# A change to a kernel

A Trainium2 kernel in raw Bass. Each change is traced through the code before it is run; then its result is given, and at the end why.

## The inputs

From the reference program:

~~~python
D_MODEL = 2048
BATCH = 1
SEQ = 256
DEPTH = 1
CHUNK = 64
EPS = 1e-6
POOL_WIDTH = 1024
POOL_WINDOWS = (2, 4, 8, 16)
N_POOL_GROUPS = 4
POOL_GROUP = POOL_WIDTH // N_POOL_GROUPS
N_Q_HEADS = 16
N_KV_HEADS = 4
HEAD_DIM = 64
ATTN_WIDTH = N_Q_HEADS * HEAD_DIM
KV_WIDTH = N_KV_HEADS * HEAD_DIM
WINDOW = 128
WINDOW_CHUNKS = WINDOW // CHUNK
CONV_WIDTH = 1024
CONV_KERNEL = 31
N_BRANCHES = 3
IN_SPLITS = (POOL_WIDTH, POOL_WIDTH, ATTN_WIDTH, KV_WIDTH, KV_WIDTH, ATTN_WIDTH,
             CONV_WIDTH, CONV_WIDTH, CONV_WIDTH, N_BRANCHES * D_MODEL)
IN_WIDTH = 2 * POOL_WIDTH + 2 * ATTN_WIDTH + 2 * KV_WIDTH + 3 * CONV_WIDTH + N_BRANCHES * D_MODEL
kernel_name = "hybrid_pool_swa_conformer_parallel"
_drawn_inputs = setup_inputs
def setup_inputs(seed: int = 0) -> dict:
    key = jax.random.key(seed)
    ks = jax.random.split(key, 20)
    f32 = jnp.float32
    def nrm(k, shape, scale):
        return jax.random.normal(k, shape, f32) * scale
    L, D = DEPTH, D_MODEL
    return {
        "x": nrm(ks[0], (BATCH, SEQ, D), 1.0),
        "c": nrm(ks[1], (BATCH, D), 1.0),
        "norm_g": 1.0 + nrm(ks[2], (L, D), 0.05),
        "w_ada": nrm(ks[3], (L, D, 3 * D), 0.5 * D ** -0.5),
        "b_ada": nrm(ks[4], (L, 3 * D), 0.01),
        "w_in": nrm(ks[5], (L, D, IN_WIDTH), D ** -0.5),
        "pool_w": nrm(ks[6], (L, N_POOL_GROUPS, POOL_GROUP, POOL_GROUP), POOL_GROUP ** -0.5),
        "pool_scale": 1.0 + nrm(ks[7], (L, POOL_WIDTH), 0.1),
        "attn_sink": nrm(ks[8], (L, N_Q_HEADS), 1.0),
        "conv_dw": nrm(ks[9], (L, CONV_KERNEL, CONV_WIDTH), CONV_KERNEL ** -0.5),
        "conv_dw_b": nrm(ks[10], (L, CONV_WIDTH), 0.01),
        "conv_ln_g": 1.0 + nrm(ks[11], (L, CONV_WIDTH), 0.05),
        "conv_ln_b": nrm(ks[12], (L, CONV_WIDTH), 0.01),
        "conv_pw": nrm(ks[13], (L, CONV_WIDTH, CONV_WIDTH), CONV_WIDTH ** -0.5),
        "w_branch_pool": nrm(ks[14], (L, POOL_WIDTH, D), POOL_WIDTH ** -0.5),
        "w_branch_attn": nrm(ks[15], (L, ATTN_WIDTH, D), ATTN_WIDTH ** -0.5),
        "w_branch_conv": nrm(ks[16], (L, CONV_WIDTH, D), CONV_WIDTH ** -0.5),
        "w_out": nrm(ks[17], (L, D, D), D ** -0.5),
        "final_g": 1.0 + nrm(ks[18], (D,), 0.05),
    }
def setup_inputs(seed=0):
    import zlib
    import numpy as np
    out = dict(_drawn_inputs(seed))
    spreads = {}
    factors = {'norm_g': 6.072,
     'b_ada': 8.0,
     'pool_scale': 5.814,
     'attn_sink': 8.0,
     'conv_dw_b': 64.0,
     'conv_ln_g': 49.522,
     'conv_ln_b': 200.0}
    for name, (base, spread) in spreads.items():
        noise = np.random.default_rng([zlib.crc32(name.encode()), seed]).standard_normal(out[name].shape)
        drawn = base * np.exp(spread * noise) if base else spread * noise
        out[name] = __import__('jax').numpy.asarray(drawn.astype(out[name].dtype))
    for name, factor in factors.items():
        out[name] = (out[name] * factor).astype(out[name].dtype)
    return out
~~~

## The kernel

This version passes the check below. Parts that the changes do not touch are left out, as marked.

~~~python
import concourse.bass as bass
from concourse import mybir
from contextlib import ExitStack
P = 128
D_MODEL, SEQ = 2048, 256
TH = SEQ // P
KT = D_MODEL // P
COLS = 512
PK = 4
RING = 4
EPS = 1e-6
BRANCH = 1024
BT = BRANCH // P
TAPS = 31
HEADS, KV_HEADS, HEAD_DIM = 16, 4, 64
GROUP = HEADS // KV_HEADS
CHUNK = 64
WINDOWS = (2, 4, 8, 16)
PAD = 16
SLOT = TAPS - 1 + SEQ
COL_POOL_U, COL_POOL_Z, COL_Q, COL_KV, COL_ATTN_Z = 0, 1024, 2048, 3072, 3584
COL_CONV_A, COL_CONV_B, COL_CONV_Z, COL_GATES = 4608, 5632, 6656, 7680
MASKED = -1e30
V_NORM_G, V_B_ADA, V_POOL_SCALE, V_DW_B, V_LN_G, V_LN_B, V_ROWS = 0, 16, 64, 72, 80, 88, 96
CHUNKS = [("a0", 4), ("b0", 4), ("a1", 4), ("b1", 4), ("u0", 4), ("u1", 4), ("zp0", 4), ("zp1", 4),
# ... lines 26 to 30 left out
OPEN = ("a0", "b0", "a1", "b1", "u0", "u1", "zp0")
QUARTERS = 4
WIDTH = len(OPEN)
OPENING = WIDTH * QUARTERS
STAY = 2
NUM, CHUNK_OF, END = {}, {}, {}
_m, _n = 0, 0
for _name, _pieces in CHUNKS:
    for _i in range(_pieces):
# ... lines 40 to 44 left out
        NUM[_name] = _n
        _n += 1
M_END = _m
LOADS = []
for _i in range(4):
    LOADS += [("shift", 0, _i), ("scale", 0, _i)]
for _k in range(QUARTERS):
    for _j in range(WIDTH):
        LOADS += [("weights", WIDTH * _k + _j, 0)]
        if _k + 1 < QUARTERS and 2 <= _j < 6:
            LOADS += [("shift", _k + 1, _j - 2), ("scale", _k + 1, _j - 2)]
GATE_AFTER = (112, 113, 115, 116, 118, 119, 121, 122, 124, 125, 127, 128, 130, 131, 133, 134)
# ... lines 57 to 60 left out
LOAD_OF = {load: g for g, load in enumerate(LOADS)}
RAWS = 6
SLOT_OF, BEFORE = [], []
# ... lines 64 to 69 left out
def load_of(m):
    return LOAD_OF["weights", m, 0]
def landed(g):
    return 16 * sum(s == SLOT_OF[g] for s in SLOT_OF[:g + 1])
def shifts(g):
    return sum(load[0] == "shift" for load in LOADS[:g + 1])
def raws(g):
    return g + 1 - shifts(g)
TAPS_AT = {m: 4 for m in range(26, 88)}
QUAD = 32
def program(nc, a, out):
    F32 = mybir.dt.float32
    F32R = mybir.dt.float32r
    ALU = mybir.AluOpType
    ACT = mybir.ActivationFunctionType
    AX = mybir.AxisListType.X
    HALF = D_MODEL // 2
    base = 16512
    KB = 1024
    def at(name, shape, dt, offset):
        return nc.alloc_sbuf_tensor_at(name, shape, dt, offset=base + offset)
    act_h = at("act_h", [P, KT, SEQ], F32R, 0)
    act_l = at("act_l", [P, KT, SEQ], F32R, 16 * KB)
    wh = at("wh", [P, RING, PK, COLS], F32R, 32 * KB)
    wl = at("wl", [P, RING, PK, COLS], F32R, 64 * KB)
    raw = [at(f"raw{s}", [P, PK, COLS], F32, offset * KB) for s, offset in enumerate((96, 104, 112, 120, 128, 184))]
    square_out = at("square_out", [P, D_MODEL], F32, 144 * KB)
    h_tmp = at("h_tmp", [P, PK, SEQ], F32, 136 * KB)
    x_chan = at("x_chan", [P, KT, SEQ], F32, 144 * KB)
    x_tok = at("x_tok", [P, TH, D_MODEL], F32, 160 * KB)
    ada_sums = at("ada_sums", [P, COLS], F32, 176 * KB)
    shift_rows = at("shift_rows", [P, COLS], F32, 178 * KB)
# ... lines 102 to 138 left out
    ident = at("ident", [P, P], F32, 200 * KB)
    ones = at("ones", [P, P], F32, 200 * KB + 512)
    vec = at("vec", [P, V_ROWS], F32, 201 * KB)
# ... lines 142 to 145 left out
    small = at("small", [P, 128], F32, 201 * KB + 6016)
# ... lines 147 to 153 left out
    mod_scale = small[:, 52:56]
    mod_shift = small[:, 56:60]
# ... lines 156 to 162 left out
    out_sum = small[:, 90:92]
    x_var = small[:, 92:94]
    newton = small[:, 94:96]
    pick = small[:, 96:97]
    ctx = ExitStack()
    with ctx:
        def bank(name, shape):
            return ctx.enter_context(nc.psum_tensor(name, shape, F32))
        def sem(name):
            return ctx.enter_context(nc.semaphore(name))
        acc = [bank("acc_even", [P, TH, COLS]), bank("acc_odd", [P, TH, COLS])]
        pa = bank("side_a", [P, 2 * COLS])
        pb = bank("side_b", [P, 2 * COLS])
        pa_tok = pa[:, :].rearrange("p (h c) -> p h c", h=TH)
        pb_tok = pb[:, :].rearrange("p (h c) -> p h c", h=TH)
        x_loaded, vec_loaded, tap_loaded = sem("x_loaded"), sem("vec_loaded"), sem("tap_loaded")
        c_loaded, sink_loaded, pool_w_loaded = sem("c_loaded"), sem("sink_loaded"), sem("pool_w_loaded")
        gate_b_loaded, x_res_loaded, final_loaded = sem("gate_b_loaded"), sem("x_res_loaded"), sem("final_loaded")
        stored = sem("stored")
        loaded = [sem(f"loaded_{s}") for s in range(RAWS)]
        high_done = sem("high_done")
        raw_done = sem("raw_done")
        shift_done = sem("shift_done")
        used = sem("used")
        acc_free = [sem("acc_even_free"), sem("acc_odd_free")]
        pool_chain, dve_chain = sem("pool_chain"), sem("dve_chain")
        ident_ready, consts_ready, pads_ready = sem("ident_ready"), sem("consts_ready"), sem("pads_ready")
        counts_ready = sem("counts_ready")
        vec_t, vec_ready, c_ready = sem("vec_transposed"), sem("vec_ready"), sem("c_ready")
        c_spread, pick_ready = sem("c_spread"), sem("pick_ready")
        part_copied, part_added, part_done = sem("part_copied"), sem("part_added"), sem("part_done")
        part_silu = sem("part_silu")
        var_ready, root_ready = sem("var_ready"), sem("root_ready")
        x_squared, x_scaled = sem("x_squared"), sem("x_scaled")
        x_t, x_copied = sem("x_transposed"), sem("x_copied")
        shift_copied = sem("shift_copied")
        mod_t, mod_ready = sem("mod_transposed"), sem("mod_ready")
        h_full, h_high, h_ready = sem("h_full"), sem("h_high"), sem("h_ready")
# ... lines 201 to 226 left out
        x_rows = a["x"][0].rearrange("(h p) n -> p h n", p=P)
        out_rows = out[0].rearrange("(h p) n -> p h n", p=P)
        SOURCE = {"a0": (w_in, COL_CONV_A), "a1": (w_in, COL_CONV_A + COLS), "b0": (w_in, COL_CONV_B),
# ... lines 230 to 242 left out
        def freed(name):
            return acc_free[NUM[name] % 2], NUM[name] // 2 + 1
        def sums_of(name):
            return acc[NUM[name] % 2] if name in NUM else pa_tok
        PARTS = WIDTH - STAY
        part_banks = [pa[:, 0:COLS], pa[:, COLS:2 * COLS], pb[:, COLS:2 * COLS]]
        def part_turn(m, h):
            return 2 * (PARTS * (m // WIDTH) + m % WIDTH - STAY) + h
        def x_side(b):
            return acc[b % 2][:, :, :].rearrange("p h (t s) -> p (h t) s", s=SEQ)
        UNITS = 2 * KV_HEADS
        PAIRS = GROUP // 2
        def unit_pair(u):
            return u // 4
        def unit_heads(u):
            for n in range(GROUP):
                j = n // PAIRS
                yield n, j, 2 * unit_pair(u) + j, PAIRS * (u // 2 % 2) + n % PAIRS
        def score_step(u):
            return 71 + 2 * u
        @block.sync
        def _(sp):
            sp.dma_start(c_in, a["c"][0].rearrange("(p k) -> p k", k=KT)).then_inc(c_loaded, 16)
            sp.dma_start(x_tok[:, :, :], x_rows).then_inc(x_loaded, 16)
            for g, (kind, q, i) in enumerate(LOADS):
                before = BEFORE[g]
                if before >= 0 and LOADS[before][0] == "shift":
                    sp.wait_ge(shift_done, shifts(before))
                elif before >= 0:
                    sp.wait_ge(raw_done, raws(before))
                if kind == "weights":
                    name, piece, _ = CHUNK_OF[q]
                    w, col = SOURCE[name]
                    k0 = PK * piece
                else:
                    w, k0 = w_ada, PK * i
                    col = COLS * q + {"shift": 0, "scale": D_MODEL, "gate": 2 * D_MODEL}[kind]
                sp.dma_start(raw[SLOT_OF[g]][:, :, :], w[:, k0:k0 + PK, col:col + COLS]).then_inc(loaded[SLOT_OF[g]], 16)
            for h in range(TH):
                sp.wait_ge(out_ready, h + 1)
                sp.dma_start(out_rows[:, h, 0:HALF], x_res[:, h, 0:HALF]).then_inc(stored, 16)
            sp.wait_ge(stored, 16 * 2 * TH)
        @block.gpsimd
        def _(pool):
            count = [0]
            def chained(ins):
                count[0] += 1
                ins.then_inc(pool_chain, 1)
                pool.wait_ge(pool_chain, count[0])
            chained(nc.gpsimd.memset(ident[:, :], 0.0))
            nc.gpsimd.affine_select(out=ident[:, :], in_=ident[:, :], compare_op=ALU.not_equal, fill=1.0,
                                    base=0, pattern=[[-1, P]], channel_multiplier=1).then_inc(ident_ready, 1)
            for row, name, rows in ((V_NORM_G, "norm_g", 16), (V_B_ADA, "b_ada", 48),
                                    (V_POOL_SCALE, "pool_scale", 8), (V_DW_B, "conv_dw_b", 8),
                                    (V_LN_G, "conv_ln_g", 8), (V_LN_B, "conv_ln_b", 8)):
                pool.dma_start(vec_rows[row:row + rows, :], a[name][0].rearrange("(r p) -> r p", p=P)
                               ).then_inc(vec_loaded, 16)
            tap_view = a["conv_dw"][0].rearrange("k (t c) -> (k t) c", c=P)
            for i in range(2):
                pool.dma_start(tap_rows[0:124, i, :], tap_view[124 * i:124 * (i + 1), :]).then_inc(tap_loaded, 16)
            pool.dma_start(sinks, a["attn_sink"][0, :].partition_broadcast(P)).then_inc(sink_loaded, 16)
            nc.gpsimd.iota(inv_count[:, 3, :], pattern=[[1, PAD]], base=1, channel_multiplier=0,
                           allow_small_or_imprecise_dtypes=True).then_inc(counts_ready, 1)
            nc.gpsimd.memset(ones[:, :], 1.0)
            chained(nc.gpsimd.memset(mask[:, :], 0.0))
            nc.gpsimd.memset(mask[0:CHUNK, CHUNK:P], MASKED)
            nc.gpsimd.memset(mask[0:CHUNK, P + 3 * CHUNK:P + 4 * CHUNK], MASKED)
            nc.gpsimd.memset(mask[CHUNK:P, P:P + CHUNK], MASKED).then_inc(consts_ready, 1)
            pool.wait_ge(x_t, 4)
            pool.dma_start(pool_w[:, :, :, :], a["pool_w"][0].rearrange("g (k p) n -> p g k n", p=P)
                           ).then_inc(pool_w_loaded, 16)
            pool.wait_ge(h_ready, 4)
            nc.gpsimd.memset(conv_slots[:, 2:BT + 2, 0:TAPS - 1], 0.0)
            nc.gpsimd.memset(pool_in[:, :, 0:PAD], 0.0).then_inc(pads_ready, 1)
            pool.wait_ge(used, END["pw1"])
            pool.dma_start(x_res[:, :, :], x_rows).then_inc(x_res_loaded, 16)
            pool.dma_start(final_rows[:, :], a["final_g"].partition_broadcast(P)).then_inc(final_loaded, 16)
            pool.wait_ge(y_t, 6)
            pool.dma_start(gate_rows[:, :], a["b_ada"][0, 2 * D_MODEL:3 * D_MODEL].partition_broadcast(P)
                           ).then_inc(gate_b_loaded, 16)
        @block.scalar
        def _(act):
            def split(m):
                if m < M_END:
                    g = load_of(m)
                    act.wait_ge(loaded[SLOT_OF[g]], landed(g))
                    if m >= RING:
                        act.wait_ge(used, m - RING + 1)
                    nc.scalar.activation(wh[:, m % RING], raw[SLOT_OF[g]][:, :, :], ACT.Copy).then_inc(high_done, 1)
            def evacuate(name, dst, func):
                act.wait_ge(used, END[name])
                nc.scalar.activation(dst, sums_of(name)[:, :, :], func).then_inc(acc_free[NUM[name] % 2], 1)
            def spread(dst, src, ready, count, signal):
                act.wait_ge(ready, count)
                nc.scalar.activation(dst, src, ACT.Copy).then_inc(signal, 1)
            def by_tiles(bank_):
                return bank_[:, :].rearrange("p (t s) -> p t s", t=4)
            act.wait_ge(c_loaded, 16)
            nc.scalar.activation(c_act, c_in, ACT.Silu).then_inc(c_ready, 1)
            act.wait_ge(x_loaded, 16)
            for h in range(TH):
                if h:
                    act.wait_ge(x_squared, h)
                nc.scalar.activation(square_out[:, :], x_tok[:, h, :], ACT.Square,
                                     accum_out=x_sum[:, h:h + 1]).then_inc(x_squared, 1)
# ... lines 348 to 350 left out
                spread(x_chan[:, 4 * b:4 * b + 4, :], x_side(b), x_t, b + 1, x_copied)
            def copy_shift(q):
                spread(shift_rows[:, :], pb[:, 0:COLS], shift_done, 4 * (q + 1), shift_copied)
            def modulate(q):
                act.wait_ge(mod_ready, q + 1)
                if q:
                    act.wait_ge(h_ready, q)
                for t in range(PK):
                    last = nc.scalar.activation(h_tmp[:, t, :], x_chan[:, PK * q + t, :], ACT.Identity,
                                                scale=mod_scale[:, t:t + 1], bias=mod_shift[:, t:t + 1])
                last.then_inc(h_full, 1)
                act.wait_ge(h_full, q + 1)
                nc.scalar.activation(act_h[:, PK * q:PK * q + PK, :], h_tmp[:, :, :], ACT.Copy).then_inc(h_high, 1)
            def keep(m):
                act.wait_ge(used, m + 1)
                for h in range(TH):
                    nc.scalar.activation(part[CHUNK_OF[m][0]][:, h, :], part_banks[part_turn(m, h) % 3], ACT.Copy
                                         ).then_inc(part_copied, 1)
            copy_shift(0)
            split(0)
            modulate(0)
            for k in range(QUARTERS - 1):
                m = WIDTH * k
                split(m + 1)
# ... lines 375 to 391 left out
            def softmax_exp(u):
                width = P * (u % 2 + 1)
                act.wait_ge(max_ready, u + 1)
                for g in range(GROUP):
                    cols = slice(g * width, (g + 1) * width)
                    nc.scalar.activation(probs[:, cols], probs[:, cols], ACT.Exp, bias=neg_max[:, g:g + 1],
                                         accum_out=denom[:, g:g + 1])
                nc.scalar.activation(sink_exp, sink_exp, ACT.Exp).then_inc(exp_done, 1)
            def copy_probs(u):
                width = COLS * (u % 2 + 1)
                act.wait_ge(probs_td, u + 1)
                nc.scalar.activation(probs_t[:, :, :].rearrange("p k c -> p (k c)")[:, 0:width],
                                     pb[:, 0:width], ACT.Copy).then_inc(probs_copied, 1)
            def take_q(i):
                name = f"q{i}"
                act.wait_ge(used, END[name])
                for h in range(TH):
                    last = nc.scalar.activation(
                        q_tok[:, h, :].rearrange("p (g k d) -> p k g d", k=2, g=GROUP),
                        sums_of(name)[:, h, :].rearrange("p (k g d) -> p k g d", k=2, g=GROUP), ACT.Copy)
                last.then_inc(acc_free[NUM[name] % 2], 1)
            def gate_sigmoid(name, buffer, merges):
                if merges:
                    act.wait_ge(merged_ready, merges)
                evacuate(name, gate_sig[buffer][:, :, :], ACT.Sigmoid)
            def square_result(j, h, ready):
                act.wait_ge(res_ready, ready)
                if j or h:
                    act.wait_ge(res_squared, TH * j + h)
                nc.scalar.activation(square_dump, x_res[:, h, bass.ts(j, COLS)], ACT.Square,
                                     accum_out=out_sums[:, 4 * h + j:4 * h + j + 1]).then_inc(res_squared, 1)
# ... lines 423 to 526 left out
        def _(dve):
            count = [0]
            def chained(ins):
                count[0] += 1
                ins.then_inc(dve_chain, 1)
                dve.wait_ge(dve_chain, count[0])
            def split(m):
                if m < M_END:
                    dve.wait_ge(high_done, m + 1)
                    nc.vector.tensor_tensor(wl[:, m % RING], raw[SLOT_OF[load_of(m)]][:, :, :],
                                            wh[:, m % RING].bitcast(F32), ALU.subtract).then_inc(raw_done, 1)
            def low_halves(number, dst_h, dst_l, src):
                dve.wait_ge(y_high, number)
                nc.vector.tensor_tensor(dst_l, src[:, :].rearrange("p (t s) -> p t s", t=4),
                                        dst_h.bitcast(F32), ALU.subtract).then_inc(y_ready, 1)
            def inverse_root(root, var, tmp, number):
                dve.wait_ge(root_ready, number)
                chained(nc.vector.reciprocal(root, root))
                chained(nc.vector.scalar_tensor_tensor(tmp, root, -0.5, root, ALU.mult, ALU.mult))
                chained(nc.vector.tensor_tensor(tmp, tmp, var, ALU.mult))
                chained(nc.vector.scalar_tensor_tensor(root, tmp, 1.5, root, ALU.add, ALU.mult))
            def vectors():
                dve.wait_ge(vec_t, 1)
                nc.vector.tensor_copy(vec[:, :], pa[:, 0:V_ROWS])
                nc.vector.tensor_copy(taps[:, :].rearrange("p (i r) -> p i r", i=2),
                                      pa[:, 128:640].rearrange("p (i r) -> p i r", i=2)[:, :, 0:124]
                                      ).then_inc(vec_ready, 1)
                dve.wait_ge(vec_ready, 1)
                scale_b = vec[:, V_B_ADA + KT:V_B_ADA + 2 * KT]
                chained(nc.vector.tensor_scalar(scale_b, scale_b, 1.0, None, ALU.add))
            def scale_piece(q, i):
                g = LOAD_OF["scale", q, i]
                if q and i == 0:
                    dve.wait_ge(mod_t, q)
                dve.wait_ge(loaded[SLOT_OF[g]], landed(g))
                if i:
                    dve.wait_ge(raw_done, raws(LOAD_OF["scale", q, i - 1]))
                for t in range(PK):
                    src, column = raw[SLOT_OF[g]][:, t, :], c_act[:, PK * i + t:PK * i + t + 1]
                    if i == 0 and t == 0:
                        last = nc.vector.tensor_scalar(ada_sums[:, :], src, column, None, ALU.mult)
                    else:
                        last = nc.vector.scalar_tensor_tensor(ada_sums[:, :], src, column, ada_sums[:, :],
                                                              ALU.mult, ALU.add)
                    if t < PK - 1:
                        chained(last)
                last.then_inc(raw_done, 1)
            def modulation_columns(q):
                k = PK * q
                dve.wait_ge(mod_t, q + 1)
                if q:
                    dve.wait_ge(h_high, q)
                chained(nc.vector.tensor_tensor(mod_scale, pb[:, PK:2 * PK], vec[:, V_B_ADA + KT + k:V_B_ADA + KT + k + 4],
                                                ALU.add))
                nc.vector.tensor_tensor(mod_shift, pb[:, 0:PK], vec[:, V_B_ADA + k:V_B_ADA + k + 4], ALU.add)
                nc.vector.tensor_tensor(mod_scale, mod_scale, vec[:, V_NORM_G + k:V_NORM_G + k + 4], ALU.mult
                                        ).then_inc(mod_ready, 1)
            def hidden_low(q):
                dve.wait_ge(h_high, q + 1)
                nc.vector.tensor_tensor(act_l[:, PK * q:PK * q + PK, :], h_tmp[:, :, :],
                                        act_h[:, PK * q:PK * q + PK, :].bitcast(F32), ALU.subtract).then_inc(h_ready, 1)
            def add_part(m):
                total = part[CHUNK_OF[m][0]]
                dve.wait_ge(used, m + 1)
                dve.wait_ge(part_copied, 2 * PARTS)
                for h in range(TH):
                    nc.vector.tensor_tensor(total[:, h, :], part_banks[part_turn(m, h) % 3], total[:, h, :], ALU.add
                                            ).then_inc(part_added, 1)
            def last_part(name):
                total = part[name][:, :, :]
                dve.wait_ge(used, END[name])
                dve.wait_ge(part_added, 4 * PARTS)
                ins = nc.vector.tensor_tensor(total, sums_of(name)[:, :, :], total, ALU.add)
                if name in NUM:
                    ins.then_inc(acc_free[NUM[name] % 2], 1)
                    dve.wait_ge(*freed(name))
                    nc.vector.engine_nop().then_inc(part_done, 1)
                else:
                    ins.then_inc(part_done, 1)
            dve.wait_ge(c_ready, 1)
            nc.vector.tensor_copy(c_wide[:, :, :], c_act.unsqueeze(2).broadcast_to([P, KT, QUAD])).then_inc(c_spread, 1)
            dve.wait_ge(ident_ready, 1)
            nc.vector.tensor_reduce(pick, ident[:, :].rearrange("p (a b) -> p b a", b=QUAD)[:, 0:1, :], AX, ALU.add
                                    ).then_inc(pick_ready, 1)
            scale_piece(0, 0)
            dve.wait_ge(x_squared, 2)
            nc.vector.tensor_scalar(x_var, x_sum, 1.0 / D_MODEL, EPS, ALU.mult, ALU.add).then_inc(var_ready, 1)
            dve.wait_ge(var_ready, 1)
            inverse_root(x_rstd, x_var, newton, 1)
            for h in range(TH):
                last = nc.vector.tensor_scalar(x_tok[:, h, :], x_tok[:, h, :], x_rstd[:, h:h + 1], None, ALU.mult)
            last.then_inc(x_scaled, 1)
            scale_piece(0, 1)
            vectors()
            scale_piece(0, 2)
            dve.wait_ge(counts_ready, 1)
            for g in range(4):
                chained(nc.vector.tensor_scalar(inv_count[:, g, :], inv_count[:, 3, :], float(WINDOWS[g]), None, ALU.min))
            chained(nc.vector.reciprocal(inv_count[:, :, :], inv_count[:, :, :]))
            scale_piece(0, 3)
            modulation_columns(0)
            split(0)
            hidden_low(0)
            for k in range(QUARTERS - 1):
                m = WIDTH * k
                split(m + 1)
# ... lines 633 to 694 left out
            def pool_gated(i):
                half = zs_pool[:, :, bass.ts(i, COLS)]
                dve.wait_ge(pool_mm, i + 1)
                if i:
                    dve.wait_ge(*freed("zp1"))
                else:
                    dve.wait_ge(part_silu, 2)
                nc.vector.tensor_tensor(half, (pb_tok, pa_tok)[i], pool_silu[i][:, :, :], ALU.mult
                                        ).then_inc(pool_z_used, 1)
# ... lines 704 to 726 left out
            def denominators(u):
                dve.wait_ge(exp_done, u + 1)
                chained(nc.vector.tensor_tensor(denom, denom, sink_exp, ALU.add))
                nc.vector.reciprocal(inv_den, denom).then_inc(denom_ready, 1)
            def attend(u):
                h = u % 2
                dve.wait_ge(pv_done, u + 1)
                dve.wait_ge(denom_ready, u + 1)
                dve.wait_ge(*freed(f"za{unit_pair(u)}"))
                for n, _, hkv, g in unit_heads(u):
                    z = zs_attn[:, h, bass.ts(hkv * GROUP + g, HEAD_DIM)]
                    last = nc.vector.scalar_tensor_tensor(z, pb[:, bass.ts(n, HEAD_DIM)], inv_den[:, n:n + 1], z,
                                                          ALU.mult, ALU.mult)
                last.then_inc(attn_ready, 1)
# ... lines 741 to 773 left out
            def residual(j):
                name, cols = f"o{j}", bass.ts(j, COLS)
                dve.wait_ge(used, END[name])
                if j:
                    dve.wait_ge(res_ready, j)
                nc.vector.tensor_tensor(out_tmp[:, :, :], sums_of(name)[:, :, :],
                                        gate_rows[:, cols].unsqueeze(1).broadcast_to([P, TH, COLS]), ALU.mult
                                        ).then_inc(acc_free[NUM[name] % 2], 1)
                dve.wait_ge(*freed(name))
                nc.vector.tensor_tensor(x_res[:, :, cols], x_res[:, :, cols], out_tmp[:, :, :], ALU.add
                                        ).then_inc(res_ready, 1)
            def scale_result(j):
                cols = bass.ts(j, COLS)
                if j == 0:
                    dve.wait_ge(final_loaded, 16)
                dve.wait_ge(res_squared, TH * (j + 1))
                nc.vector.tensor_tensor(x_res[:, :, cols], x_res[:, :, cols],
                                        final_rows[:, cols].unsqueeze(1).broadcast_to([P, TH, COLS]), ALU.mult)
# ... lines 792 to 911 left out
        def _(pe):
            def products(lhs_h, lhs_l, k, slot, i, sums, h, begin, end):
                tokens = slice(P * h, P * (h + 1))
                xh, xl = lhs_h[:, k, tokens], lhs_l[:, k, tokens]
                nc.tensor.matmul(sums, xh, wh[:, slot, i, :], start=begin, stop=False)
                nc.tensor.matmul(sums, xh, wl[:, slot, i, :], start=False, stop=False)
                return nc.tensor.matmul(sums, xl, wh[:, slot, i, :], start=False, stop=end)
            def piece(lhs_h, lhs_l, k0, m, sums, first, last):
                pe.wait_ge(raw_done, raws(load_of(m)))
                for i in range(PK):
                    for h in range(TH):
                        ins = products(lhs_h, lhs_l, k0 + i, m % RING, i, sums[:, h, :], h,
                                       first and i == 0, last and i == PK - 1)
                ins.then_inc(used, 1)
            def transpose4(dst, src, ready):
                for t in range(4):
                    for h in range(TH):
                        ins = nc.tensor.transpose(dst[:, SEQ * t + P * h:SEQ * t + P * (h + 1)],
                                                  src(h, t), ident[:, :])
                ins.then_inc(ready, 1)
            def block_of(buf, col=0):
                return lambda h, t: buf[:, h, col + P * t:col + P * (t + 1)]
            def shift_piece(q, i):
                g = LOAD_OF["shift", q, i]
                pe.wait_ge(loaded[SLOT_OF[g]], landed(g))
                if q and i == 0:
                    pe.wait_ge(mod_ready, q)
                for t in range(PK):
                    rows = slice(QUAD * t, QUAD * (t + 1))
                    ins = nc.tensor.matmul(pb[rows, 0:COLS], c_wide[:, PK * i + t, :], raw[SLOT_OF[g]][:, t, :],
                                           start=(i == 0), stop=(i == 3), tile_position=(0, QUAD * t))
                ins.then_inc(shift_done, 1)
            def modulation(q):
                pe.wait_ge(shift_copied, q + 1)
                pe.wait_ge(pick_ready, 1)
                for t in range(PK):
                    nc.tensor.matmul(pb[:, t:t + 1], shift_rows[:, P * t:P * (t + 1)], pick, start=True, stop=True)
                pe.wait_ge(raw_done, raws(LOAD_OF["scale", q, 3]))
                pe.wait_ge(consts_ready, 1)
                for t in range(PK):
                    ins = nc.tensor.matmul(pb[:, PK + t:PK + t + 1], ada_sums[:, P * t:P * (t + 1)], ones[:, 0:1],
                                           start=True, stop=True)
                ins.then_inc(mod_t, 1)
            def halves(m):
                pe.wait_ge(raw_done, raws(load_of(m)))
                for h in range(TH):
                    turn = part_turn(m, h)
                    if 3 <= turn < 3 + 2 * PARTS:
                        pe.wait_ge(part_copied, turn - 2)
                    elif turn >= 3:
                        pe.wait_ge(part_added, turn - 2 - 2 * PARTS)
                    for i in range(PK):
                        ins = products(act_h, act_l, PK * (m // WIDTH) + i, m % RING, i, part_banks[turn % 3], h,
                                       i == 0, i == PK - 1)
                ins.then_inc(used, 1)
            pe.wait_ge(c_spread, 1)
            shift_piece(0, 0)
            shift_piece(0, 1)
            pe.wait_ge(ident_ready, 1)
            pe.wait_ge(x_scaled, 1)
            for b in range(4):
                if b >= 2:
                    pe.wait_ge(x_copied, b - 1)
                dst = x_side(b)
                for t in range(4):
                    for h in range(TH):
                        ins = nc.tensor.transpose(dst[:, t, P * h:P * (h + 1)],
                                                  x_tok[:, h, COLS * b + P * t:COLS * b + P * (t + 1)], ident[:, :])
                ins.then_inc(x_t, 1)
            pe.wait_ge(vec_loaded, 16 * 6)
            pe.wait_ge(tap_loaded, 16 * 2)
            nc.tensor.transpose(pa[:, 0:V_ROWS], vec_rows[0:V_ROWS, :], ident[0:V_ROWS, 0:V_ROWS])
            nc.tensor.transpose(pa[:, 128:252], tap_rows[0:124, 0, :], ident[0:124, 0:124])
            nc.tensor.transpose(pa[:, 384:508], tap_rows[0:124, 1, :], ident[0:124, 0:124]).then_inc(vec_t, 1)
            shift_piece(0, 2)
            shift_piece(0, 3)
            modulation(0)
            pe.wait_ge(x_copied, 4)
            pe.wait_ge(vec_ready, 1)
            for k in range(QUARTERS - 1):
                pe.wait_ge(h_ready, k + 1)
                for j in range(WIDTH):
                    m = WIDTH * k + j
                    if j < STAY:
                        piece(act_h, act_l, PK * k, m, sums_of(OPEN[j]), k == 0, False)
                    else:
                        halves(m)
                    if 1 <= j < 5:
                        shift_piece(k + 1, j - 1)
                    if j == 5:
                        modulation(k + 1)
            pe.wait_ge(h_ready, QUARTERS)
            def pool_mix(i):
                pe.wait_ge(mixed_ready, i + 1)
                pe.wait_ge(pool_w_loaded, 16)
                pe.wait_ge(u_copied, i + 1)
                dst = (pb, pa)[i]
                for h in range(TH):
                    for gg in range(2):
                        g = 2 * i + gg
                        for k in range(2):
                            lo = PAD + P * h
                            ins = nc.tensor.matmul(dst[:, COLS * h + SEQ * gg:COLS * h + SEQ * (gg + 1)],
                                                   pool_in[:, 2 * g + k, lo:lo + P], pool_w[:, g, k, :],
                                                   start=(k == 0), stop=(k == 1))
                ins.then_inc(pool_mm, 1)
            def unit_scores(u):
                h = u % 2
                width = P * (h + 1)
                if u:
                    pe.wait_ge(scores_read, u)
                pe.wait_ge(q_copied, 1 + min(u, 1))
                pe.wait_ge(k_copied, 1)
                for n, j, hkv, g in sorted(unit_heads(u), key=lambda head: (head[3], head[1])):
                    rows = slice(HEAD_DIM * j, HEAD_DIM * (j + 1))
                    ins = nc.tensor.matmul(pa[:, SEQ * n:SEQ * n + width], q_chan[rows, unit_pair(u), g, P * h:P * (h + 1)],
                                           k_chan[rows, unit_pair(u), 0:width], start=True, stop=True)
                ins.then_inc(scores_done, 1)
            def unit_transpose(u):
                h = u % 2
                width = P * (h + 1)
                pe.wait_ge(exp_done, u + 1)
                if u:
                    pe.wait_ge(attn_ready, u)
                for kt in range(h + 1):
                    for g in range(GROUP):
                        ins = nc.tensor.transpose(pb[:, COLS * kt + P * g:COLS * kt + P * (g + 1)],
                                                  probs[:, g * width + P * kt:g * width + P * (kt + 1)], ident[:, :])
                ins.then_inc(probs_td, 1)
            def unit_values(u):
                h = u % 2
                pe.wait_ge(probs_copied, u + 1)
                for n, _, hkv, _ in unit_heads(u):
                    for kt in range(h + 1):
                        ins = nc.tensor.matmul(pb[:, HEAD_DIM * n:HEAD_DIM * (n + 1)],
                                               probs_t[:, kt, P * n:P * (n + 1)],
                                               kv_tok[:, kt, SEQ + HEAD_DIM * hkv:SEQ + HEAD_DIM * (hkv + 1)],
                                               start=(kt == 0), stop=(kt == h))
                ins.then_inc(pv_done, 1)
            def column_sums(dst, ready):
                nc.tensor.matmul(dst, ones[:, :], ln_stat[:, :], start=True, stop=True).then_inc(ready, 1)
# ... lines 1053 to 1169 left out
_INPUTS = ["x", "c", "norm_g", "w_ada", "b_ada", "w_in", "pool_w", "pool_scale", "attn_sink", "conv_dw",
           "conv_dw_b", "conv_ln_g", "conv_ln_b", "conv_pw", "w_branch_pool", "w_branch_attn",
           "w_branch_conv", "w_out", "final_g"]
def kernel(**inputs):
# ... lines 1174 to 1178 left out
    for name in _INPUTS:
        array = np.ascontiguousarray(inputs[name])
        arrays[f"in_{name}"] = array
        args[name] = nc.dram_tensor(f"in_{name}", array.shape, mybir.dt.from_np(array.dtype),
                                    kind="ExternalInput").ap()
    out = nc.dram_tensor("out", (1, SEQ, D_MODEL), mybir.dt.float32, kind="ExternalOutput").ap()
# ... lines 1185 to 1188 left out
~~~

## The check

Each version is built for the chip and then run in the instruction-level simulator with its race detector on. The run must end, and the outputs must be finite and agree with the reference within bounds. A version can fail by a data race, a semaphore race, a deadlock, NaN or inf, wrong values, a read of memory that it has not written, or a refusal by the build. The simulator fills memory that was never written with NaN and refuses most reads of bytes that still belong to an earlier tile.

## Change 1, to the kernel above

~~~diff
--- before.py
+++ after.py
@@ -45,9 +45,7 @@
         NUM[_name] = _n
         _n += 1
 M_END = _m
-LOADS = []
-for _i in range(4):
-    LOADS += [("shift", 0, _i), ("scale", 0, _i)]
+LOADS = [(_kind, 0, _i) for _kind in ("scale", "shift") for _i in range(4)]
 for _k in range(QUARTERS):
     for _j in range(WIDTH):
         LOADS += [("weights", WIDTH * _k + _j, 0)]
@@ -163,7 +161,6 @@
     out_sum = small[:, 90:92]
     x_var = small[:, 92:94]
     newton = small[:, 94:96]
-    pick = small[:, 96:97]
     ctx = ExitStack()
     with ctx:
         def bank(name, shape):
@@ -175,7 +172,8 @@
         pb = bank("side_b", [P, 2 * COLS])
         pa_tok = pa[:, :].rearrange("p (h c) -> p h c", h=TH)
         pb_tok = pb[:, :].rearrange("p (h c) -> p h c", h=TH)
-        x_loaded, vec_loaded, tap_loaded = sem("x_loaded"), sem("vec_loaded"), sem("tap_loaded")
+        x_loaded = [sem("x_low_loaded"), sem("x_high_loaded")]
+        vec_loaded, tap_loaded = sem("vec_loaded"), sem("tap_loaded")
         c_loaded, sink_loaded, pool_w_loaded = sem("c_loaded"), sem("sink_loaded"), sem("pool_w_loaded")
         gate_b_loaded, x_res_loaded, final_loaded = sem("gate_b_loaded"), sem("x_res_loaded"), sem("final_loaded")
         stored = sem("stored")
@@ -189,7 +187,8 @@
         ident_ready, consts_ready, pads_ready = sem("ident_ready"), sem("consts_ready"), sem("pads_ready")
         counts_ready = sem("counts_ready")
         vec_t, vec_ready, c_ready = sem("vec_transposed"), sem("vec_ready"), sem("c_ready")
-        c_spread, pick_ready = sem("c_spread"), sem("pick_ready")
+        c_spread = sem("c_spread")
+        first_loaded, first_high, first_low = sem("first_half_loaded"), sem("first_half_high"), sem("first_half_low")
         part_copied, part_added, part_done = sem("part_copied"), sem("part_added"), sem("part_done")
         part_silu = sem("part_silu")
         var_ready, root_ready = sem("var_ready"), sem("root_ready")
@@ -248,6 +247,8 @@
         part_banks = [pa[:, 0:COLS], pa[:, COLS:2 * COLS], pb[:, COLS:2 * COLS]]
         def part_turn(m, h):
             return 2 * (PARTS * (m // WIDTH) + m % WIDTH - STAY) + h
+        def scale_columns(q):
+            return pb[:, 1:1 + PK] if q else pb[:, COLS:COLS + PK]
         def x_side(b):
             return acc[b % 2][:, :, :].rearrange("p h (t s) -> p (h t) s", s=SEQ)
         UNITS = 2 * KV_HEADS
@@ -263,8 +264,10 @@
         @block.sync
         def _(sp):
             sp.dma_start(c_in, a["c"][0].rearrange("(p k) -> p k", k=KT)).then_inc(c_loaded, 16)
-            sp.dma_start(x_tok[:, :, :], x_rows).then_inc(x_loaded, 16)
             for g, (kind, q, i) in enumerate(LOADS):
+                if g == 1:
+                    for h in range(TH):
+                        sp.dma_start(x_tok[:, h, :], x_rows[:, h, :]).then_inc(x_loaded[h], 16)
                 before = BEFORE[g]
                 if before >= 0 and LOADS[before][0] == "shift":
                     sp.wait_ge(shift_done, shifts(before))
@@ -277,7 +280,13 @@
                 else:
                     w, k0 = w_ada, PK * i
                     col = COLS * q + {"shift": 0, "scale": D_MODEL, "gate": 2 * D_MODEL}[kind]
-                sp.dma_start(raw[SLOT_OF[g]][:, :, :], w[:, k0:k0 + PK, col:col + COLS]).then_inc(loaded[SLOT_OF[g]], 16)
+                first = 0
+                if g == load_of(0):
+                    first = PK // 2
+                    sp.dma_start(raw[SLOT_OF[g]][:, 0:first, :], w[:, k0:k0 + first, col:col + COLS]
+                                 ).then_inc(first_loaded, 16)
+                sp.dma_start(raw[SLOT_OF[g]][:, first:PK, :], w[:, k0 + first:k0 + PK, col:col + COLS]
+                             ).then_inc(loaded[SLOT_OF[g]], 16)
             for h in range(TH):
                 sp.wait_ge(out_ready, h + 1)
                 sp.dma_start(out_rows[:, h, 0:HALF], x_res[:, h, 0:HALF]).then_inc(stored, 16)
@@ -311,7 +320,7 @@
             pool.wait_ge(x_t, 4)
             pool.dma_start(pool_w[:, :, :, :], a["pool_w"][0].rearrange("g (k p) n -> p g k n", p=P)
                            ).then_inc(pool_w_loaded, 16)
-            pool.wait_ge(h_ready, 4)
+            pool.wait_ge(h_ready, KT)
             nc.gpsimd.memset(conv_slots[:, 2:BT + 2, 0:TAPS - 1], 0.0)
             nc.gpsimd.memset(pool_in[:, :, 0:PAD], 0.0).then_inc(pads_ready, 1)
             pool.wait_ge(used, END["pw1"])
@@ -339,8 +348,8 @@
                 return bank_[:, :].rearrange("p (t s) -> p t s", t=4)
             act.wait_ge(c_loaded, 16)
             nc.scalar.activation(c_act, c_in, ACT.Silu).then_inc(c_ready, 1)
-            act.wait_ge(x_loaded, 16)
             for h in range(TH):
+                act.wait_ge(x_loaded[h], 16)
                 if h:
                     act.wait_ge(x_squared, h)
                 nc.scalar.activation(square_out[:, :], x_tok[:, h, :], ACT.Square,
@@ -351,24 +360,40 @@
                 spread(x_chan[:, 4 * b:4 * b + 4, :], x_side(b), x_t, b + 1, x_copied)
             def copy_shift(q):
                 spread(shift_rows[:, :], pb[:, 0:COLS], shift_done, 4 * (q + 1), shift_copied)
+            def first_split(half):
+                g = load_of(0)
+                tiles = slice(PK // 2 * half, PK // 2 * (half + 1))
+                if half:
+                    act.wait_ge(loaded[SLOT_OF[g]], landed(g))
+                else:
+                    act.wait_ge(first_loaded, 16)
+                nc.scalar.activation(wh[:, 0, tiles, :], raw[SLOT_OF[g]][:, tiles, :], ACT.Copy
+                                     ).then_inc(high_done if half else first_high, 1)
+            def modulate_tile(t):
+                act.wait_ge(mod_ready, 1)
+                nc.scalar.activation(act_h[:, t, :], x_chan[:, t, :], ACT.Identity, scale=mod_scale[:, t:t + 1],
+                                     bias=mod_shift[:, t:t + 1]).then_inc(h_high, 1)
             def modulate(q):
                 act.wait_ge(mod_ready, q + 1)
-                if q:
-                    act.wait_ge(h_ready, q)
+                act.wait_ge(h_ready, PK * q)
                 for t in range(PK):
                     last = nc.scalar.activation(h_tmp[:, t, :], x_chan[:, PK * q + t, :], ACT.Identity,
                                                 scale=mod_scale[:, t:t + 1], bias=mod_shift[:, t:t + 1])
                 last.then_inc(h_full, 1)
-                act.wait_ge(h_full, q + 1)
-                nc.scalar.activation(act_h[:, PK * q:PK * q + PK, :], h_tmp[:, :, :], ACT.Copy).then_inc(h_high, 1)
+                act.wait_ge(h_full, q)
+                nc.scalar.activation(act_h[:, PK * q:PK * q + PK, :], h_tmp[:, :, :], ACT.Copy).then_inc(h_high, PK)
             def keep(m):
                 act.wait_ge(used, m + 1)
                 for h in range(TH):
                     nc.scalar.activation(part[CHUNK_OF[m][0]][:, h, :], part_banks[part_turn(m, h) % 3], ACT.Copy
                                          ).then_inc(part_copied, 1)
             copy_shift(0)
-            split(0)
-            modulate(0)
+            first_split(0)
+            modulate_tile(0)
+            modulate_tile(1)
+            first_split(1)
+            modulate_tile(2)
+            modulate_tile(3)
             for k in range(QUARTERS - 1):
                 m = WIDTH * k
                 split(m + 1)
@@ -571,20 +596,36 @@
                     if t < PK - 1:
                         chained(last)
                 last.then_inc(raw_done, 1)
+            def first_split(half):
+                g = load_of(0)
+                tiles = slice(PK // 2 * half, PK // 2 * (half + 1))
+                dve.wait_ge(high_done if half else first_high, 1)
+                nc.vector.tensor_tensor(wl[:, 0, tiles, :], raw[SLOT_OF[g]][:, tiles, :],
+                                        wh[:, 0, tiles, :].bitcast(F32), ALU.subtract
+                                        ).then_inc(raw_done if half else first_low, 1)
             def modulation_columns(q):
                 k = PK * q
                 dve.wait_ge(mod_t, q + 1)
                 if q:
-                    dve.wait_ge(h_high, q)
-                chained(nc.vector.tensor_tensor(mod_scale, pb[:, PK:2 * PK], vec[:, V_B_ADA + KT + k:V_B_ADA + KT + k + 4],
+                    dve.wait_ge(h_high, PK * q)
+                chained(nc.vector.tensor_tensor(mod_scale, scale_columns(q), vec[:, V_B_ADA + KT + k:V_B_ADA + KT + k + 4],
                                                 ALU.add))
-                nc.vector.tensor_tensor(mod_shift, pb[:, 0:PK], vec[:, V_B_ADA + k:V_B_ADA + k + 4], ALU.add)
-                nc.vector.tensor_tensor(mod_scale, mod_scale, vec[:, V_NORM_G + k:V_NORM_G + k + 4], ALU.mult
+                nc.vector.tensor_tensor(mod_scale, mod_scale, vec[:, V_NORM_G + k:V_NORM_G + k + 4], ALU.mult)
+                groups = pb[:, 0:COLS].rearrange("p (t g r) -> p t g r", t=PK, g=PK)[:, :, :, 0]
+                chained(nc.vector.tensor_reduce(mod_shift, groups, AX, ALU.add))
+                nc.vector.tensor_tensor(mod_shift, mod_shift, vec[:, V_B_ADA + k:V_B_ADA + k + 4], ALU.add
                                         ).then_inc(mod_ready, 1)
+            def hidden_tile(t):
+                dve.wait_ge(mod_ready, 1)
+                chained(nc.vector.tensor_scalar(h_tmp[:, t, :], x_chan[:, t, :], mod_scale[:, t:t + 1],
+                                                mod_shift[:, t:t + 1], ALU.mult, ALU.add))
+                dve.wait_ge(h_high, t + 1)
+                nc.vector.tensor_tensor(act_l[:, t, :], h_tmp[:, t, :], act_h[:, t, :].bitcast(F32), ALU.subtract
+                                        ).then_inc(h_ready, 1)
             def hidden_low(q):
-                dve.wait_ge(h_high, q + 1)
+                dve.wait_ge(h_high, PK * (q + 1))
                 nc.vector.tensor_tensor(act_l[:, PK * q:PK * q + PK, :], h_tmp[:, :, :],
-                                        act_h[:, PK * q:PK * q + PK, :].bitcast(F32), ALU.subtract).then_inc(h_ready, 1)
+                                        act_h[:, PK * q:PK * q + PK, :].bitcast(F32), ALU.subtract).then_inc(h_ready, PK)
             def add_part(m):
                 total = part[CHUNK_OF[m][0]]
                 dve.wait_ge(used, m + 1)
@@ -605,9 +646,6 @@
                     ins.then_inc(part_done, 1)
             dve.wait_ge(c_ready, 1)
             nc.vector.tensor_copy(c_wide[:, :, :], c_act.unsqueeze(2).broadcast_to([P, KT, QUAD])).then_inc(c_spread, 1)
-            dve.wait_ge(ident_ready, 1)
-            nc.vector.tensor_reduce(pick, ident[:, :].rearrange("p (a b) -> p b a", b=QUAD)[:, 0:1, :], AX, ALU.add
-                                    ).then_inc(pick_ready, 1)
             scale_piece(0, 0)
             dve.wait_ge(x_squared, 2)
             nc.vector.tensor_scalar(x_var, x_sum, 1.0 / D_MODEL, EPS, ALU.mult, ALU.add).then_inc(var_ready, 1)
@@ -617,16 +655,20 @@
                 last = nc.vector.tensor_scalar(x_tok[:, h, :], x_tok[:, h, :], x_rstd[:, h:h + 1], None, ALU.mult)
             last.then_inc(x_scaled, 1)
             scale_piece(0, 1)
+            scale_piece(0, 2)
+            scale_piece(0, 3)
             vectors()
-            scale_piece(0, 2)
+            modulation_columns(0)
+            hidden_tile(0)
+            first_split(0)
+            hidden_tile(1)
+            first_split(1)
+            hidden_tile(2)
+            hidden_tile(3)
             dve.wait_ge(counts_ready, 1)
             for g in range(4):
                 chained(nc.vector.tensor_scalar(inv_count[:, g, :], inv_count[:, 3, :], float(WINDOWS[g]), None, ALU.min))
             chained(nc.vector.reciprocal(inv_count[:, :, :], inv_count[:, :, :]))
-            scale_piece(0, 3)
-            modulation_columns(0)
-            split(0)
-            hidden_low(0)
             for k in range(QUARTERS - 1):
                 m = WIDTH * k
                 split(m + 1)
@@ -923,6 +965,16 @@
                         ins = products(lhs_h, lhs_l, k0 + i, m % RING, i, sums[:, h, :], h,
                                        first and i == 0, last and i == PK - 1)
                 ins.then_inc(used, 1)
+            def first_piece(sums):
+                for i in range(PK):
+                    pe.wait_ge(h_ready, i + 1)
+                    if i == 0:
+                        pe.wait_ge(first_low, 1)
+                    if i == PK // 2:
+                        pe.wait_ge(raw_done, raws(load_of(0)))
+                    for h in range(TH):
+                        ins = products(act_h, act_l, i, 0, i, sums[:, h, :], h, i == 0, False)
+                ins.then_inc(used, 1)
             def transpose4(dst, src, ready):
                 for t in range(4):
                     for h in range(TH):
@@ -941,16 +993,19 @@
                     ins = nc.tensor.matmul(pb[rows, 0:COLS], c_wide[:, PK * i + t, :], raw[SLOT_OF[g]][:, t, :],
                                            start=(i == 0), stop=(i == 3), tile_position=(0, QUAD * t))
                 ins.then_inc(shift_done, 1)
-            def modulation(q):
-                pe.wait_ge(shift_copied, q + 1)
-                pe.wait_ge(pick_ready, 1)
-                for t in range(PK):
-                    nc.tensor.matmul(pb[:, t:t + 1], shift_rows[:, P * t:P * (t + 1)], pick, start=True, stop=True)
+            def scale_sums(q):
                 pe.wait_ge(raw_done, raws(LOAD_OF["scale", q, 3]))
                 pe.wait_ge(consts_ready, 1)
                 for t in range(PK):
-                    ins = nc.tensor.matmul(pb[:, PK + t:PK + t + 1], ada_sums[:, P * t:P * (t + 1)], ones[:, 0:1],
+                    ins = nc.tensor.matmul(scale_columns(q)[:, t:t + 1], ada_sums[:, P * t:P * (t + 1)], ones[:, 0:1],
                                            start=True, stop=True)
+                return ins
+            def modulation(q):
+                pe.wait_ge(shift_copied, q + 1)
+                for t in range(PK):
+                    ins = nc.tensor.transpose(pb[:, P * t:P * (t + 1)], shift_rows[:, P * t:P * (t + 1)], ident[:, :])
+                if q:
+                    ins = scale_sums(q)
                 ins.then_inc(mod_t, 1)
             def halves(m):
                 pe.wait_ge(raw_done, raws(load_of(m)))
@@ -964,12 +1019,7 @@
                         ins = products(act_h, act_l, PK * (m // WIDTH) + i, m % RING, i, part_banks[turn % 3], h,
                                        i == 0, i == PK - 1)
                 ins.then_inc(used, 1)
-            pe.wait_ge(c_spread, 1)
-            shift_piece(0, 0)
-            shift_piece(0, 1)
-            pe.wait_ge(ident_ready, 1)
-            pe.wait_ge(x_scaled, 1)
-            for b in range(4):
+            def x_transposes(b):
                 if b >= 2:
                     pe.wait_ge(x_copied, b - 1)
                 dst = x_side(b)
@@ -978,21 +1028,34 @@
                         ins = nc.tensor.transpose(dst[:, t, P * h:P * (h + 1)],
                                                   x_tok[:, h, COLS * b + P * t:COLS * b + P * (t + 1)], ident[:, :])
                 ins.then_inc(x_t, 1)
+            pe.wait_ge(ident_ready, 1)
+            pe.wait_ge(x_scaled, 1)
+            pe.wait_ge(c_spread, 1)
+            x_transposes(0)
+            x_transposes(1)
+            shift_piece(0, 0)
+            x_transposes(2)
+            shift_piece(0, 1)
+            x_transposes(3)
             pe.wait_ge(vec_loaded, 16 * 6)
             pe.wait_ge(tap_loaded, 16 * 2)
             nc.tensor.transpose(pa[:, 0:V_ROWS], vec_rows[0:V_ROWS, :], ident[0:V_ROWS, 0:V_ROWS])
             nc.tensor.transpose(pa[:, 128:252], tap_rows[0:124, 0, :], ident[0:124, 0:124])
             nc.tensor.transpose(pa[:, 384:508], tap_rows[0:124, 1, :], ident[0:124, 0:124]).then_inc(vec_t, 1)
             shift_piece(0, 2)
+            scale_sums(0)
             shift_piece(0, 3)
             modulation(0)
             pe.wait_ge(x_copied, 4)
             pe.wait_ge(vec_ready, 1)
             for k in range(QUARTERS - 1):
-                pe.wait_ge(h_ready, k + 1)
+                if k:
+                    pe.wait_ge(h_ready, PK * (k + 1))
                 for j in range(WIDTH):
                     m = WIDTH * k + j
-                    if j < STAY:
+                    if m == 0:
+                        first_piece(sums_of(OPEN[0]))
+                    elif j < STAY:
                         piece(act_h, act_l, PK * k, m, sums_of(OPEN[j]), k == 0, False)
                     else:
                         halves(m)
@@ -1000,7 +1063,7 @@
                         shift_piece(k + 1, j - 1)
                     if j == 5:
                         modulation(k + 1)
-            pe.wait_ge(h_ready, QUARTERS)
+            pe.wait_ge(h_ready, KT)
             def pool_mix(i):
                 pe.wait_ge(mixed_ready, i + 1)
                 pe.wait_ge(pool_w_loaded, 16)
~~~

### Trace

1. Hunks in order.
 - `LOADS` puts four scale loads before four shift loads.
 - `pick` (`small[:, 96:97]`) and `pick_ready` go.
 - `x_loaded` becomes two semaphores; `first_loaded`, `first_high` and `first_low` are added.
 - `scale_columns(q)`: `pb[:, 512:516]` for q = 0, else `pb[:, 1:5]`.
 - Sync: x goes as two DMAs after load 0; the load of piece 0 is split into tiles 0:2 and 2:4.
 - Pool waits for `h_ready` at `KT`.
 - Scalar: `first_split`, `modulate_tile`; `modulate` recounts `h_ready`, `h_full`, `h_high`.
 - Vector: `first_split`, `hidden_tile`, a new `modulation_columns`, recounted `hidden_low`, reordered opening.
 - Tensor: `first_piece`, `scale_sums`, transposes in `modulation`, reordered opening, recounted `h_ready` waits.

2. Load order. Loads 0..3 are scale, 4..7 shift, 8 is weights 0. `raws` gives 1, 2, 3, 4 for the scale loads, still 4 at load 7, and 5 at load 8. Vector increments `raw_done` in `scale_piece(0,0..3)`, then in `first_split(1)`: 1 to 5, the same order. The slot assignment lines are left out; `BEFORE` and `landed` are derived from `LOADS`, so they follow the new order if the assignment does.

3. Can the opening deadlock? Sync needs releases by scale pieces and shift pieces. `scale_piece(0,0)` needs load 0 and `c_act`. x follows load 0 unconditionally, so `x_squared`, `x_scaled` and the x transposes proceed. `shift_piece(0,0)` now stands after `x_transposes(1)`, which needs only `x_scaled`; Vector reaches `x_scaled` after `scale_piece(0,0)`. `x_transposes(2)` needs `x_copied` ≥ 1, given by Scalar after `x_t` 1. Vector then runs scale pieces 1..3 and waits in `vectors()` for `vec_t`, which the tensor queue signals after `x_transposes(3)` and before `scale_sums(0)`. `scale_sums(0)` needs `raw_done` 4, already produced before `vectors()`. No cycle.

4. x loads. Scalar waits `x_loaded[h]` before squaring half h; Vector writes `x_tok` after `x_squared` ≥ 2. Each half has its own semaphore, so the shared-semaphore hazard does not arise.

5. Is the first weight piece ordered? Both DMAs go out after the same slot wait. Tiles 0:2 signal `first_loaded` 16; tiles 2:4 signal `loaded[...]` 16, so `landed` keeps its count. Scalar writes `wh` halves, giving `first_high` 1 and `high_done` 1. Vector waits for each, and gives `first_low` 1 and `raw_done` 5. The slot is reused only after `raw_done` 5, and Vector had then waited on both halves' Scalar reads. `split(1)` on Vector still waits `high_done` 2. The count agrees.

6. Does the transposed shift hold the same number? `shift_piece` fills quadrant t with 32 equal rows of partial sums, accumulated over i = 0..3. `copy_shift` puts all 128 rows in `shift_rows`. The transpose puts `shift_rows[r, 128t+p]` in `pb[p, 128t+r]`. `groups` reads r = 0, 32, 64, 96 for each t, a shape of [128, 4, 4]; the reduction over the last axis gives [128, 4], the sum that `pick` formed. Values agree, and every column read was written.

7. Do scale columns damage it? For q ≥ 1 the four matmuls write columns 1..4 after the transposes; only columns 0, 32, 64, ... are read as shift. Each has `start=True`, which by the Trainium skill's page "PSUM — Partial Sum Buffer" clears bits over the bank and leaves data. For q = 0 the columns lie in the other bank of `pb`, so `scale_sums(0)` between the shift accumulations 2 and 3 clears nothing of that group. That placement would have broken the sum had the columns stayed in bank 0.

8. PSUM order. The transposes overwrite `pb[:, 0:512]` after `shift_copied`. Vector reads after `mod_t`; matmuls complete in program order as the page "TensorE: Matmul & The Clock Gate" states, so the last transpose's increment for q = 0 covers `scale_sums(0)`. `shift_piece(q+1, 0)` needs `mod_ready` ≥ q+1, incremented after both PSUM reads: `scale_columns` by the first chained add, `groups` by the chained reduce. `part_banks[2]` shares the bank of the q = 0 columns; its first write comes after `first_piece`, which needs `h_ready`, later than `mod_ready`. Closed.

9. `modulation_columns` itself. The add is chained before the multiply reads `mod_scale`; the reduce is chained before the final add. The multiply carries no increment, yet the later chained reduce and `mod_ready` sit behind it in Vector's strict FIFO. Each instruction has at most one PSUM input.

10. Is `x_chan` ordered before Vector's new read in `hidden_tile`? There is no direct wait on `x_copied`. Vector waited for `mod_t` 1; the tensor queue gave it after `x_transposes(2)` waited `x_copied` ≥ 1, which covers tiles 0..3. The transitive chain orders it.

11. `hidden_tile(t)`: chained write of `h_tmp[:, t]`, then `h_high` ≥ t+1, then `act_l`. Scalar's `modulate_tile(t)` computes the same expression into F32R. The two engines may round differently by an fp32 ulp, but low = `h_tmp` − high, so high plus low restores `h_tmp`.
 Interleaving: Vector tile 0, split 0, tile 1, split 1, tiles 2, 3; Scalar split 0, tiles 0, 1, split 1, tiles 2, 3. Vector's tile 0 needs Scalar's tile 0, which needs only `mod_ready`. No reverse wait exists.

12. Counts. After quarter 0, `h_high` = 4 and `h_ready` = 4. `modulate(1)` waits `h_ready` 4, increments `h_full` to 1 and waits 1, since quarter 0 no longer raises it; `h_high` goes to 8. `hidden_low(1)` waits 8, `h_ready` goes to 8. `modulation_columns(1)` waits `h_high` 4, so `mod_scale` is free; Vector's own reads were chained. At q = 3, `h_high` and `h_ready` reach 16 = `KT`, the value the pool and tensor queues wait for.
 One question is an increment of 4 on a compute instruction. The skill's overview says compute semaphores go by 1; this is stated as a general constraint, and `then_inc` takes the amount as an argument. Whether the builder refuses 4 is not shown, so this is residual risk.

13. `first_piece`: i = 0 waits `h_ready` 1 and `first_low` 1; i = 2 waits `h_ready` 3 and `raw_done` 5; i = 3 waits `h_ready` 4. It uses `act_h[:, i]` and slot 0, with start only at i = 0, once per bank h. `acc` was freed by `x_copied` 4. One `used` increment, as before. For k = 1, `h_ready` 8 is waited for.

14. Removed blocks. `pick` has no remaining printed reader; the wait for `ident_ready` on the tensor queue stands before every transpose. The moved `inv_count` work keeps its `counts_ready` wait.

15. Weighing: no unordered access, mismatched count or wrong column is found. The riskiest new access is Vector's read of `x_chan`, closed by `pe.wait_ge(x_copied, b - 1)` ahead of `mod_t`. The increment by `PK` and the unseen slot lines remain as doubt. The forecast is a pass.

Verdict before the run: it passes the check (chance of passing: 82 in 100).

### Result

The version passed the check. It also gave the right result on a Trainium2 chip.

## Why change 1 passed

A near version failed with a semaphore race:

~~~text
SemaphoreRace: Activation (I-558) waits for semaphore $100 x_loaded >= 16, which can be met by SP (I-119) (incremented it to 16) and also by SP (I-120) (incremented it to 32): on hardware the wait may pass after either.
~~~

From that version to this one:

~~~diff
--- before.py
+++ after.py
@@ -173,5 +173,6 @@
         pa_tok = pa[:, :].rearrange("p (h c) -> p h c", h=TH)
         pb_tok = pb[:, :].rearrange("p (h c) -> p h c", h=TH)
-        x_loaded, vec_loaded, tap_loaded = sem("x_loaded"), sem("vec_loaded"), sem("tap_loaded")
+        x_loaded = [sem("x_low_loaded"), sem("x_high_loaded")]
+        vec_loaded, tap_loaded = sem("vec_loaded"), sem("tap_loaded")
         c_loaded, sink_loaded, pool_w_loaded = sem("c_loaded"), sem("sink_loaded"), sem("pool_w_loaded")
         gate_b_loaded, x_res_loaded, final_loaded = sem("gate_b_loaded"), sem("x_res_loaded"), sem("final_loaded")
@@ -267,5 +268,5 @@
                 if g == 1:
                     for h in range(TH):
-                        sp.dma_start(x_tok[:, h, :], x_rows[:, h, :]).then_inc(x_loaded, 16)
+                        sp.dma_start(x_tok[:, h, :], x_rows[:, h, :]).then_inc(x_loaded[h], 16)
                 before = BEFORE[g]
                 if before >= 0 and LOADS[before][0] == "shift":
@@ -349,5 +350,5 @@
             nc.scalar.activation(c_act, c_in, ACT.Silu).then_inc(c_ready, 1)
             for h in range(TH):
-                act.wait_ge(x_loaded, 16 * (h + 1))
+                act.wait_ge(x_loaded[h], 16)
                 if h:
                     act.wait_ge(x_squared, h)
@@ -616,4 +617,5 @@
                                         ).then_inc(mod_ready, 1)
             def hidden_tile(t):
+                dve.wait_ge(mod_ready, 1)
                 chained(nc.vector.tensor_scalar(h_tmp[:, t, :], x_chan[:, t, :], mod_scale[:, t:t + 1],
                                                 mod_shift[:, t:t + 1], ALU.mult, ALU.add))
~~~

The easiest place to break is the new load of x in two DMAs. In the near version both halves used `.then_inc(x_loaded, 16)`, and Scalar waited for `x_loaded, 16 * (h + 1)`. The message names the pair: the wait for 16 by I-558 can be met by I-119 or by I-120. So `ACT.Square` of half 0 could start on bytes of `x_tok[:, 0, :]` that had not landed.

The deciding rule is in the message and in the Trainium skill's DMA page: a count of 16 on a semaphore shared by two DMAs in flight does not say which DMA finished, since engines of both can fill it. That page reports stale reads on trn2 from such sharing, gone with one semaphore per in-flight buffer. The near version on a chip: not run.

Here `x_loaded = [sem("x_low_loaded"), sem("x_high_loaded")]`, with `.then_inc(x_loaded[h], 16)` and `act.wait_ge(x_loaded[h], 16)`, gives each wait one source. Before the change a single DMA and one wait for 16 did the same. The repair's other added line, `dve.wait_ge(mod_ready, 1)` in `hidden_tile`, orders Vector's own last write of `mod_shift` before its read there; the message does not concern it.

The split weight load follows the rule too: `first_loaded` counts only tiles 0:2, and `loaded[SLOT_OF[g]]` still gets one 16 per load, so `landed(g)` holds.

The trace in hindsight. The forecast was right. Step 4 decided it: "Each half has its own semaphore", the exact point on which the near version failed; step 5 carried the same check to `first_loaded`.

Step 11 is false where Scalar's tile 0 "needs only `mod_ready`": in Scalar's queue it also stands behind `copy_shift(0)` and `first_split(0)`, which waits for `first_loaded` 16. No cycle follows, since that load does not depend on the tile. Step 3 slips in the same way: `x_transposes(1)` does not need "only `x_scaled`", since the tensor queue also waits for `ident_ready` and `c_spread` before it. Both come early in the Pool and Vector queues, so again no cycle follows.

The pass settles step 12's doubt: the build accepts `.then_inc(h_ready, PK)`, and the run on the chip came out right with it. Step 2 left the slot assignment open, as its lines are left out; the pass shows that it works for the new order.

To carry over. When one DMA is split into several that are in flight together and are waited for one by one, check that each has its own semaphore; cumulative thresholds on a shared one do not tell which DMA has landed.
